# Hybrid convolution and retention encoder layer with feed-forward and final norm

A Trainium2 kernel in Tile, and a series of changes to it. Each change is traced through the code, then its result is given.

The kernel runs one encoder layer over 1024 tokens in eight blocks of 128, and it multiplies most float32 operands as high and low F32R parts with the three matmuls of `mm3`. Raw columns of `x` are split into the `hT` tiles and multiplied by `w_in` pieces scaled by `norm1_g`, while the row factor `r1` is applied when PSUM is emptied. The convolution accumulates 31 taps on the vector engine over the `glu` tiles, and retention handles each 128-token block with a decay mask, a carried state and a per-head RMS norm. The output projection adds both sides to `x` in `blk`, after which the feed-forward loops over groups of `w1` and `w2` and the final norm is stored. Pools with tagged slots hold the tiles, and Tile derives the semaphores between engines from their reads and writes.

## The reference

~~~python
import jax, jax.numpy as jnp
from jax import lax
import numpy as np
D_MODEL = 1024
BATCH = 1
SEQ = 1024
DEPTH = 1
CHUNK = 64
MIX_WIDTH = D_MODEL
CONV_WIDTH = MIX_WIDTH // 2
RET_WIDTH = MIX_WIDTH - CONV_WIDTH
RET_HEADS = 4
RET_HEAD_DIM = RET_WIDTH // RET_HEADS
CONV_KERNEL = 31
D_FF = 4 * D_MODEL
ROPE_BASE = 10000.0
EPS = 1e-6
IN_WIDTH = 2 * CONV_WIDTH + 4 * RET_WIDTH
kernel_name = "hybrid_conv_retention_encoder"
def rms_norm(x, g):
    xf = x.astype(jnp.float32)
    y = xf * lax.rsqrt(jnp.mean(xf * xf, axis=-1, keepdims=True) + EPS)
    return (y * g.astype(jnp.float32)).astype(x.dtype)
def layer_norm(x, g, b):
    xf = x.astype(jnp.float32)
    mu = jnp.mean(xf, axis=-1, keepdims=True)
    var = jnp.mean(jnp.square(xf - mu), axis=-1, keepdims=True)
    y = (xf - mu) * lax.rsqrt(var + EPS)
    return (y * g.astype(jnp.float32) + b.astype(jnp.float32)).astype(x.dtype)
def conv_group(u, w_dw, b_dw, ln_g, ln_b):
    a, gate = jnp.split(u, 2, axis=-1)
    h = a * jax.nn.sigmoid(gate)
    h = lax.conv_general_dilated(
        h, w_dw[:, None, :], window_strides=(1,),
        padding=[(CONV_KERNEL - 1, 0)],
        dimension_numbers=("NWC", "WIO", "NWC"),
        feature_group_count=CONV_WIDTH) + b_dw
    h = layer_norm(h, ln_g, ln_b)
    return jax.nn.silu(h)
def rotary(x, cos, sin):
    x1, x2 = jnp.split(x, 2, axis=-1)
    c = cos[None, :, None, :]
    s = sin[None, :, None, :]
    return jnp.concatenate([x1 * c - x2 * s, x1 * s + x2 * c], axis=-1)
def chunk_retention(q, k, v):
    b, s, h, d = q.shape
    n = s // CHUNK
    dt = q.dtype
    q = q.reshape(b, n, CHUNK, h, d)
    k = k.reshape(b, n, CHUNK, h, d)
    v = v.reshape(b, n, CHUNK, h, d)
    log_gamma = jnp.log(1.0 - jnp.exp2(-5.0 - jnp.arange(h, dtype=jnp.float32)))
    idx = jnp.arange(CHUNK, dtype=jnp.float32)
    dist = jnp.abs(idx[:, None] - idx[None, :])
    d_intra = jnp.exp(log_gamma[:, None, None] * dist[None]).astype(dt)
    w_key = jnp.exp(log_gamma[:, None] * (CHUNK - 1 - idx)[None]).astype(dt)
    w_qry = jnp.exp(log_gamma[:, None] * (idx + 1.0)[None]).astype(dt)
    g_chunk = jnp.exp(log_gamma * CHUNK).astype(dt)[None, :, None, None]
    scores = jnp.einsum("bnihd,bnjhd->bnhij", q, k) * d_intra
    o_intra = jnp.einsum("bnhij,bnjhe->bnihe", scores, v)
    kv = jnp.einsum("bnjhd,hj,bnjhe->nbhde", k, w_key, v)
    def step(state, kv_c):
        return state * g_chunk + kv_c, state
    _, s_prev = lax.scan(step, jnp.zeros((b, h, d, d), dt), kv)
    o_inter = jnp.einsum("bnihd,hi,nbhde->bnihe", q, w_qry, s_prev)
    return (o_intra + o_inter).reshape(b, s, h, d)
def retention_group(q, k, v, g, norm_g, cos, sin):
    b, s, _ = q.shape
    q = rotary(q.reshape(b, s, RET_HEADS, RET_HEAD_DIM), cos, sin)
    k = rotary(k.reshape(b, s, RET_HEADS, RET_HEAD_DIM), cos, sin) * (RET_HEAD_DIM ** -0.5)
    v = v.reshape(b, s, RET_HEADS, RET_HEAD_DIM)
    o = chunk_retention(q, k, v)
    o = rms_norm(o, norm_g.reshape(RET_HEADS, RET_HEAD_DIM))
    return o.reshape(b, s, RET_WIDTH) * jax.nn.silu(g)
def setup_inputs(seed: int = 0) -> dict:
    key = jax.random.key(seed)
    ks = jax.random.split(key, 16)
    f32 = jnp.float32
    nrm = lambda k, shape, scale: jax.random.normal(k, shape, f32) * scale
    return {
        "x": nrm(ks[0], (BATCH, SEQ, D_MODEL), 1.0),
        "norm1_g": 1.0 + nrm(ks[1], (DEPTH, D_MODEL), 0.02),
        "w_in": nrm(ks[2], (DEPTH, D_MODEL, IN_WIDTH), D_MODEL ** -0.5),
        "conv_w": nrm(ks[3], (DEPTH, CONV_KERNEL, CONV_WIDTH), CONV_KERNEL ** -0.5),
        "conv_b": nrm(ks[4], (DEPTH, CONV_WIDTH), 0.02),
        "conv_ln_g": 1.0 + nrm(ks[5], (DEPTH, CONV_WIDTH), 0.02),
        "conv_ln_b": nrm(ks[6], (DEPTH, CONV_WIDTH), 0.02),
        "ret_norm_g": 1.0 + nrm(ks[7], (DEPTH, RET_WIDTH), 0.02),
        "w_out": nrm(ks[8], (DEPTH, MIX_WIDTH, D_MODEL), MIX_WIDTH ** -0.5),
        "norm2_g": 1.0 + nrm(ks[9], (DEPTH, D_MODEL), 0.02),
        "w_ff1": nrm(ks[10], (DEPTH, D_MODEL, D_FF), D_MODEL ** -0.5),
        "w_ff2": nrm(ks[11], (DEPTH, D_FF, D_MODEL), D_FF ** -0.5),
        "final_g": 1.0 + nrm(ks[12], (D_MODEL,), 0.02),
    }
def reference(x, norm1_g, w_in, conv_w, conv_b, conv_ln_g, conv_ln_b, ret_norm_g,
              w_out, norm2_g, w_ff1, w_ff2, final_g):
    s = x.shape[1]
    pos = jnp.arange(s, dtype=jnp.float32)
    inv_freq = ROPE_BASE ** (-jnp.arange(0, RET_HEAD_DIM, 2, dtype=jnp.float32) / RET_HEAD_DIM)
    ang = pos[:, None] * inv_freq[None, :]
    cos = jnp.cos(ang).astype(x.dtype)
    sin = jnp.sin(ang).astype(x.dtype)
    split_at = [2 * CONV_WIDTH + i * RET_WIDTH for i in range(4)]
    for l in range(DEPTH):
        h = rms_norm(x, norm1_g[l])
        u = h @ w_in[l]
        u_conv, q, k, v, g = jnp.split(u, split_at, axis=-1)
        a_out = conv_group(u_conv, conv_w[l], conv_b[l], conv_ln_g[l], conv_ln_b[l])
        b_out = retention_group(q, k, v, g, ret_norm_g[l], cos, sin)
        x = x + jnp.concatenate([a_out, b_out], axis=-1) @ w_out[l]
        h = rms_norm(x, norm2_g[l])
        x = x + jnp.square(jax.nn.relu(h @ w_ff1[l])) @ w_ff2[l]
    return rms_norm(x, final_g)
_first_inputs = setup_inputs
def setup_inputs(seed=0):
    import zlib
    import numpy as np
    out = dict(_first_inputs(seed))
    spreads = {}
    factors = {'norm1_g': 2.859,
     'conv_b': 15.958,
     'conv_ln_g': 46.488,
     'conv_ln_b': 52.475,
     'ret_norm_g': 20.415,
     'norm2_g': 10.484,
     'final_g': 8.263}
    for name, (base, spread) in spreads.items():
        noise = np.random.default_rng([zlib.crc32(name.encode()), seed]).standard_normal(out[name].shape)
        drawn = base * np.exp(spread * noise) if base else spread * noise
        out[name] = __import__('jax').numpy.asarray(drawn.astype(out[name].dtype))
    for name, factor in factors.items():
        out[name] = (out[name] * factor).astype(out[name].dtype)
    return out
_narrow_inputs = setup_inputs
def setup_inputs(seed=0):
    out = dict(_narrow_inputs(seed))
    wider = {'conv_ln_g': 4.18, 'conv_ln_b': 3.82, 'ret_norm_g': 3.73, 'final_g': 3.23}
    for name, times in wider.items():
        mean = out[name].mean()
        out[name] = (mean + times * (out[name] - mean)).astype(out[name].dtype)
    return out
_drawn_inputs = setup_inputs
def setup_inputs(seed=0):
    import zlib
    import numpy as np
    out = dict(_drawn_inputs(seed))
    spreads = {}
    factors = {}
    for name, (base, spread) in spreads.items():
        noise = np.random.default_rng([zlib.crc32(name.encode()), seed]).standard_normal(out[name].shape)
        drawn = base * np.exp(spread * noise) if base else spread * noise
        out[name] = __import__('jax').numpy.asarray(drawn.astype(out[name].dtype))
    for name, factor in factors.items():
        out[name] = (out[name] * factor).astype(out[name].dtype)
    return out
~~~

## The kernel

This version passes the check below.

~~~python
from contextlib import ExitStack, contextmanager
import concourse.bass as bass
import concourse.tile as tile
from concourse import mybir
from concourse.masks import make_identity
from concourse._compat import with_exitstack
F32 = mybir.dt.float32
F32R = mybir.dt.float32r
BF16 = mybir.dt.bfloat16
AF = mybir.ActivationFunctionType
ALU = mybir.AluOpType
PSUM = bass.MemoryType.PSUM
P = 128
D = 1024
S = 1024
CW = 512
H = 4
KT = 31
PAD = KT - 1
CHUNK = 64
FF = 4096
EPS = 1e-6
ND = D // P
NB = S // P
NC = CW // P
NF = FF // P
HALF = 512
GB = 2
NG = NB // GB
@with_exitstack
def hybrid_layer_kernel(
    ctx: ExitStack,
    tc: tile.TileContext,
    x: bass.AP,
    x_cols: bass.AP,
    w_in: bass.AP,
    w_out: bass.AP,
    w1: bass.AP,
    w2: bass.AP,
    vecs: bass.AP,
    final_g: bass.AP,
    trig: bass.AP,
    decay: bass.AP,
    out: bass.AP,
):
    nc = tc.nc
    pool = lambda name, bufs, **kw: ctx.enter_context(tc.tile_pool(name=name, bufs=bufs, **kw))
    const = pool("const", 1)
    blkp = pool("blkp", NB)
    wp = pool("wp", 13)
    rawp = pool("rawp", 2)
    cp = pool("cp", 7)
    sp = pool("sp", 11)
    tiny = pool("tiny", 8)
    ps = pool("ps", 4, space=PSUM)
    pr = pool("pr", 4, space=PSUM)
    @contextmanager
    def background():
        kept = tc.cur_priority
        tc.cur_priority = kept + 1_000_000
        yield
        tc.cur_priority = kept
    ident = const.tile([P, P], F32, name="ident")
    make_identity(nc, ident)
    mhalf = const.tile([P, H], F32, name="mhalf")
    nc.gpsimd.memset(mhalf, -0.5)
    eps1 = const.tile([P, 1], F32, name="eps1")
    nc.gpsimd.memset(eps1, EPS)
    minus1 = const.tile([P, 1], F32, name="minus1")
    nc.gpsimd.memset(minus1, -1.0)
    NV = vecs.shape[1]
    vec = const.tile([P, NV], F32, name="vec")
    o = 0
    cols = {}
    for nm, n in (("n1", ND), ("n2", ND), ("lg", NC), ("lb", NC), ("rg", NC), ("cb", NC), ("cw", NC * KT)):
        cols[nm] = o
        o += n
    col = lambda nm, i: vec[:, cols[nm] + i : cols[nm] + i + 1]
    trg = const.tile([P, 2, NB, 64], F32, name="trg")
    dec = const.tile([P, H * P + 2 * H], F32, name="dec")
    mask = dec[:, 0 : H * P].rearrange("p (h t) -> p h t", h=H)
    vdec = dec[:, H * P : H * P + H]
    oeps = dec[:, H * P + H : H * P + 2 * H]
    gblk = [(1.0 - 2.0 ** (-5 - h)) ** P for h in range(H)]
    ordered = {mybir.EngineType.PE, mybir.EngineType.Activation, mybir.EngineType.DVE}
    def load_raw(src, spare=False):
        if spare:
            raw = cp.tile(list(src.shape), F32, tag="c", name="raw")
        else:
            raw = rawp.tile(list(src.shape), F32, tag="raw", name="raw")
        nc.sync.dma_start(raw, src)
        return raw
    def split(raw, scales, on_dve=False):
        w = wp.tile([P, 2] + list(raw.shape[1:]), F32R, tag="w", name="w")
        if scales is None:
            nc.scalar.activation(w[:, 0], raw, AF.Copy)
            nc.vector.tensor_tensor(w[:, 1], raw, w[:, 0].bitcast(F32), ALU.subtract)
        else:
            for i, s in enumerate(scales):
                if on_dve:
                    nc.vector.tensor_scalar(w[:, 0, i], raw[:, i], s, None, ALU.mult)
                else:
                    nc.scalar.activation(w[:, 0, i], raw[:, i], AF.Copy, scale=s)
                nc.vector.scalar_tensor_tensor(
                    w[:, 1, i], raw[:, i], s, w[:, 0, i].bitcast(F32), ALU.mult, ALU.subtract
                )
        return w
    def load_split(src, scales):
        return split(load_raw(src), scales)
    def mm3(acc, lh, ll, rh, rl, first, last):
        nc.tensor.matmul(acc, lhsT=lh, rhs=rh, start=first, stop=False)
        nc.tensor.matmul(acc, lhsT=lh, rhs=rl, start=False, stop=False)
        nc.tensor.matmul(acc, lhsT=ll, rhs=rh, start=False, stop=last)
    def rstd_of(var, scale, n=1):
        m = tiny.tile([P, H], F32, tag="m", name="m")
        nc.gpsimd.tensor_scalar(m[:, :n], var, scale, EPS, ALU.mult, ALU.add)
        r = tiny.tile([P, H], F32, tag="r", name="r")
        nc.gpsimd.tensor_tensor(r[:, :n], m[:, :n], mhalf[:, :n], ALU.pow)
        return r
    def mean_sq(src):
        tr = sp.tile([P, D], BF16, tag="s", name="trash")
        ss = tiny.tile([P, 1], F32, tag="ss1", name="ss")
        nc.scalar.activation(tr, src, AF.Square, scale=D**-0.5, accum_out=ss)
        return ss
    class Columns:
        def __init__(self):
            self.tiles = {}
        def new(self, h):
            for g in range(2):
                for k in range(2):
                    self.tiles[h, g, k] = wp.tile([P, 4, HALF], F32R, tag="w", name="cols")
        def quad(self, g, k, t):
            return self.tiles[t // 4, g, k][:, :, (t % 4) * P : (t % 4 + 1) * P]
        def block(self, d, k, t):
            return self.quad(d // 4, k, t)[:, d % 4]
        def half(self, d, k, h):
            return self.tiles[h, d // 4, k][:, d % 4]
    def columns_of(src, dst, t):
        if t % 4 == 0:
            dst.new(t // 4)
        for g in range(2):
            pt = pr.tile([P, 4, P], F32, tag="r", name="pt")
            for i in range(4):
                d = 4 * g + i
                nc.tensor.transpose(out=pt[:, i], in_=src[:, d * P : (d + 1) * P], identity=ident)
            split_evac(pt, dst.quad(g, 0, t), dst.quad(g, 1, t))
    def split_evac(src, hi, lo):
        nc.scalar.activation(hi, src, AF.Copy)
        nc.vector.tensor_tensor(lo, src, hi.bitcast(F32), ALU.subtract)
    blk = [blkp.tile([P, 2, CW], F32, tag="blk", name=f"blk{b}") for b in range(NB)]
    flat = lambda b: blk[b].rearrange("p n e -> p (n e)")
    hT = Columns()
    n1_of = lambda i: [col("n1", 2 * i), col("n1", 2 * i + 1)]
    def chunk_w(c):
        return [load_split(w_in[c, i], n1_of(i)) for i in range(ND // 2)]
    def proj_tokens(w, b, acc, d, first, last):
        lh = hT.block(d, 0, b)
        ll = hT.block(d, 1, b)
        mm3(acc, lh, ll, w[d // 2][:, 0, d % 2], w[d // 2][:, 1, d % 2], first, last)
    def bank(i):
        if i % 2:
            return pr.tile([P, HALF], F32, tag="r", name="acc")
        return ps.tile([P, HALF], F32, tag="mm", name="acc")
    def proj_group(w, blocks, i=0):
        accs = [bank(i) for _ in blocks]
        for d in range(ND):
            for a, b in zip(accs, blocks):
                proj_tokens(w, b, a, d, d == 0, d == ND - 1)
        return accs
    r1 = {}
    def evac_v(b, acc):
        nc.vector.scalar_tensor_tensor(
            blk[b][:, 0].rearrange("p (h e) -> p h e", h=H),
            acc.rearrange("p (h e) -> p h e", h=H),
            r1[b],
            vdec.unsqueeze(2).broadcast_to([P, H, P]),
            ALU.mult,
            ALU.mult,
        )
    def load_cols(t, parts=1):
        raw = cp.tile([P, ND, P], F32, tag="c", name="xcol")
        n = ND // parts
        for i in range(parts):
            nc.sync.dma_start(raw[:, i * n : (i + 1) * n], x_cols[t, :, i * n : (i + 1) * n])
        return raw
    def split_cols(raw, t):
        if t % 4 == 0:
            hT.new(t // 4)
        for g in range(2):
            split_evac(raw[:, 4 * g : 4 * g + 4], hT.quad(g, 0, t), hT.quad(g, 1, t))
    def stats(t):
        xt = cp.tile([P, D], F32, tag="c", name="xt")
        nc.sync.dma_start(xt, x[t * P : (t + 1) * P, :])
        r1[t] = const.tile([P, 1], F32, name=f"r1_{t}")
        m = tiny.tile([P, 1], F32, tag="nmr", name="m1")
        nc.gpsimd.tensor_tensor(m, mean_sq(xt), eps1, ALU.add)
        nc.gpsimd.tensor_tensor(r1[t], m, mhalf[:, 0:1], ALU.pow)
    raws = [rawp.tile([P, 2, CW], F32, tag="raw", name="raw")]
    xc = [cp.tile([P, ND, P], F32, tag="c", name="xcol")]
    nc.sync.dma_start(xc[0][:, 0:4], x_cols[0, :, 0:4])
    nc.sync.dma_start(vec, vecs)
    nc.sync.dma_start(raws[0][:, 0], w_in[0, 0][:, 0])
    nc.sync.dma_start(raws[0][:, 1], w_in[0, 0][:, 1])
    nc.sync.dma_start(xc[0][:, 4:8], x_cols[0, :, 4:8])
    raws.append(load_raw(w_in[0, 1]))
    raws += [load_raw(w_in[0, i], spare=True) for i in range(2, 4)]
    xc.append(load_cols(1))
    nc.sync.dma_start(dec, decay)
    with tc.manual_schedule(engines=ordered):
        split_cols(xc[0], 0)
        wv = [split(raws[i], n1_of(i)) for i in range(ND // 2)]
        acc0 = bank(0)
        for d in range(ND):
            proj_tokens(wv, 0, acc0, d, d == 0, d == ND - 1)
        split_cols(xc[1], 1)
    stats(0)
    for t in range(1, 4):
        if t > 1:
            split_cols(xc[t], t)
        xc.append(load_cols(t + 1))
        stats(t)
        acc = bank(0)
        for d in range(ND):
            proj_tokens(wv, t, acc, d, d == 0, d == ND - 1)
        evac_v(t - 1, acc0)
        acc0 = acc
    evac_v(3, acc0)
    for t in range(4, NB):
        if t > 4:
            xc.append(load_cols(t))
        split_cols(xc[t], t)
        stats(t)
    for b, acc in zip(range(4, 8), proj_group(wv, range(4, 8))):
        evac_v(b, acc)
    nc.sync.dma_start(trg, trig)
    ones = const.tile([P, P], F32, name="ones")
    nc.gpsimd.memset(ones, 1.0)
    r1_row = []
    for h in range(2):
        pb = pr.tile([P, 4, P], F32, tag="r", name="pb")
        for i in range(4):
            diag = sp.tile([P, P], F32, tag="s", name="diag")
            nc.gpsimd.tensor_scalar(diag, ident, r1[4 * h + i], None, ALU.mult)
            nc.tensor.matmul(pb[:, i], lhsT=ones, rhs=diag, start=True, stop=True)
        row = sp.tile([P, HALF], F32, tag="s", name="row")
        nc.scalar.activation(row, pb.rearrange("p i t -> p (i t)"), AF.Copy)
        r1_row.append(row)
    glu = []
    wc = [chunk_w(1)]
    for c in range(2):
        w = wc[c]
        for j in range(2):
            if j == 1:
                if c == 0:
                    wc.append(chunk_w(2))
                else:
                    wk = chunk_w(3)
            accs = [bank(j) for _ in range(4)]
            for d in range(ND):
                for q in range(2):
                    lo = (2 * j + q) * P
                    for h in range(2):
                        mm3(
                            accs[2 * q + h],
                            w[d // 2][:, 0, d % 2, lo : lo + P],
                            w[d // 2][:, 1, d % 2, lo : lo + P],
                            hT.half(d, 0, h),
                            hT.half(d, 1, h),
                            d == 0,
                            d == ND - 1,
                        )
            g = cp.tile([P, PAD + S], F32, tag="c", name="glu")
            nc.gpsimd.memset(g[:, 0:PAD], 0.0)
            for h in range(2):
                zg = sp.tile([P, HALF], F32, tag="s", name="zg")
                nc.vector.tensor_tensor(zg, accs[2 + h], r1_row[h], ALU.mult)
                sg = sp.tile([P, HALF], F32, tag="s", name="sg")
                nc.scalar.activation(sg, zg, AF.Sigmoid)
                sr = sp.tile([P, HALF], F32, tag="s", name="sr")
                nc.gpsimd.tensor_tensor(sr, sg, r1_row[h], ALU.mult)
                nc.vector.tensor_tensor(
                    g[:, PAD + h * HALF : PAD + (h + 1) * HALF], accs[h], sr, ALU.mult
                )
            glu.append(g)
    ys = []
    with background():
        for c in range(NC):
            y = cp.tile([P, S], F32, tag="c", name="y")
            tap = lambda k: col("cw", c * KT + k)
            nc.vector.tensor_scalar(y, glu[c][:, 0:S], tap(0), col("cb", c), ALU.mult, ALU.add)
            for k in range(1, KT):
                nc.vector.scalar_tensor_tensor(y, glu[c][:, k : k + S], tap(k), y, ALU.mult, ALU.add)
            ys.append(y)
    def rotary(b, acc, dst):
        a4 = acc.rearrange("p (h k f) -> p h k f", h=H, k=2)
        t1 = sp.tile([P, CW], F32, tag="s", name="t1")
        t2 = sp.tile([P, H, 2, 64], F32, tag="s", name="t2")
        cos = trg[:, 0, b].unsqueeze(1).broadcast_to([P, 2 * H, 64])
        sin = trg[:, 1, b].unsqueeze(1).broadcast_to([P, H, 64])
        nc.vector.scalar_tensor_tensor(
            t1.rearrange("p (k f) -> p k f", f=64), acc.rearrange("p (k f) -> p k f", f=64), r1[b], cos, ALU.mult, ALU.mult
        )
        for k in range(2):
            nc.vector.scalar_tensor_tensor(t2[:, :, k], a4[:, :, 1 - k], r1[b], sin, ALU.mult, ALU.mult)
        t14 = t1.rearrange("p (h k f) -> p h k f", h=H, k=2)
        d4 = dst.rearrange("p (h k f) -> p h k f", h=H, k=2)
        nc.vector.tensor_tensor(d4[:, :, 0], t14[:, :, 0], t2[:, :, 0], ALU.subtract)
        nc.vector.tensor_tensor(d4[:, :, 1], t14[:, :, 1], t2[:, :, 1], ALU.add)
    w = wk
    for g in range(2):
        if g == 1:
            wq = chunk_w(4)
        for b, acc in zip(range(4 * g, 4 * g + 4), proj_group(w, range(4 * g, 4 * g + 4), g)):
            rotary(b, acc, blk[b][:, 1])
    state = [None]
    def rotated(b, acc):
        qr = sp.tile([P, CW], F32, tag="s", name="qr")
        rotary(b, acc, qr)
        return qr
    def retention(b, qr):
        v = blk[b][:, 0].rearrange("p (h e) -> p h e", h=H)
        k = blk[b][:, 1].rearrange("p (h e) -> p h e", h=H)
        pk = pr.tile([P, H, P], F32, tag="r", name="pk")
        for h in range(H):
            nc.tensor.transpose(out=pk[:, h], in_=k[:, h], identity=ident)
        kT = sp.tile([P, H, P], F32, tag="s", name="kT")
        nc.scalar.activation(kT, pk, AF.Copy)
        pq = pr.tile([P, H, P], F32, tag="r", name="pq")
        for h in range(H):
            nc.tensor.transpose(out=pq[:, h], in_=qr[:, h * P : (h + 1) * P], identity=ident)
        qT = sp.tile([P, H, P], F32, tag="s", name="qT")
        nc.scalar.activation(qT, pq, AF.Copy)
        psc = pr.tile([P, H, P], F32, tag="r", name="psc")
        for h in range(H):
            nc.tensor.matmul(psc[:, h], lhsT=kT[:, h], rhs=qT[:, h], start=True, stop=True)
        sT = sp.tile([P, H, P], F32, tag="s", name="sT")
        nc.vector.tensor_tensor(sT, psc, mask, ALU.mult)
        po = pr.tile([P, H, P], F32, tag="r", name="po")
        for h in range(H):
            nc.tensor.matmul(po[:, h], lhsT=sT[:, h], rhs=v[:, h], start=True, stop=state[0] is None)
            if state[0] is not None:
                nc.tensor.matmul(po[:, h], lhsT=qT[:, h], rhs=state[0][:, h], start=False, stop=True)
        if b < NB - 1:
            pkv = pr.tile([P, H, P], F32, tag="r", name="pkv")
            for h in range(H):
                nc.tensor.matmul(pkv[:, h], lhsT=k[:, h], rhs=v[:, h], start=True, stop=True)
            new = sp.tile([P, H, P], F32, tag="s", name="state")
            if state[0] is None:
                nc.scalar.activation(new, pkv, AF.Copy)
            else:
                for h in range(H):
                    nc.vector.scalar_tensor_tensor(
                        new[:, h], state[0][:, h], gblk[h], pkv[:, h], ALU.mult, ALU.add
                    )
            state[0] = new
        ss = tiny.tile([P, H], F32, tag="ss", name="sso")
        tr = sp.tile([P, H, P], BF16, tag="s", name="trash")
        for h in range(H):
            nc.scalar.activation(tr[:, h], po[:, h], AF.Square, scale=P**-0.5, accum_out=ss[:, h : h + 1])
        m = tiny.tile([P, H], F32, tag="m", name="mo")
        nc.gpsimd.tensor_tensor(m, ss, oeps, ALU.add)
        r = tiny.tile([P, H], F32, tag="r", name="ro")
        nc.gpsimd.tensor_tensor(r, m, mhalf, ALU.pow)
        for h in range(H):
            nc.scalar.activation(v[:, h], po[:, h], AF.Copy, scale=r[:, h : h + 1])
    waiting = []
    for g in range(NG):
        if g == NG - 1:
            wg = chunk_w(5)
        blocks = range(GB * g, GB * g + GB)
        accs = proj_group(wq, blocks)
        for b, qr in waiting:
            retention(b, qr)
        waiting = [(b, rotated(b, acc)) for b, acc in zip(blocks, accs)]
    def load_wo(first, scales):
        return [
            load_split(w_out[first + c].unsqueeze(1), [col("rg", c)] if scales else None) for c in range(NC)
        ]
    for g in range(NG):
        if g == NG - 1:
            wo = load_wo(NC, True)
        blocks = range(GB * g, GB * g + GB)
        accs = proj_group(wg, blocks)
        for b, qr in waiting:
            retention(b, qr)
        waiting = []
        for b, acc in zip(blocks, accs):
            sg = sp.tile([P, CW], F32, tag="s", name="sg")
            nc.scalar.activation(sg, acc, AF.Silu, scale=r1[b])
            nc.vector.tensor_tensor(blk[b][:, 0], blk[b][:, 0], sg, ALU.mult)
    def out_proj(wo, mh, ml):
        accs = []
        for n in range(2):
            acc = ps.tile([P, HALF], F32, tag="mm", name="acc")
            for c in range(NC):
                mm3(
                    acc, mh[:, c], ml[:, c],
                    wo[c][:, 0, 0, n * HALF : (n + 1) * HALF],
                    wo[c][:, 1, 0, n * HALF : (n + 1) * HALF],
                    c == 0, c == NC - 1,
                )
            accs.append(acc)
        return accs
    def split_tiles(src):
        mh = sp.tile([P, NC, P], F32R, tag="s", name="mh")
        ml = sp.tile([P, NC, P], F32R, tag="s", name="ml")
        split_evac(src, mh, ml)
        return mh, ml
    def ret_side(b):
        xr = [sp.tile([P, HALF], F32, tag="s", name="xr") for _ in range(2)]
        for n in range(2):
            nc.sync.dma_start(xr[n], x[b * P : (b + 1) * P, n * HALF : (n + 1) * HALF])
        pt = pr.tile([P, NC, P], F32, tag="r", name="pt")
        for c in range(NC):
            nc.tensor.transpose(out=pt[:, c], in_=blk[b][:, 0, c * P : (c + 1) * P], identity=ident)
        return split_tiles(pt), xr
    normed, sides = {}, {}
    def conv_norm(b):
        py = pr.tile([P, NC, P], F32, tag="r", name="py")
        for c in range(NC):
            nc.tensor.transpose(out=py[:, c], in_=ys[c][:, b * P : (b + 1) * P], identity=ident)
        st = tiny.tile([P, 6], F32, tag="st", name="st")
        nc.vector.bn_stats(st, py.rearrange("p c e -> p (c e)"))
        mv = tiny.tile([P, 2], F32, tag="mv", name="mv")
        nc.vector.bn_aggr(mv, st)
        r = rstd_of(mv[:, 1:2], 1.0)
        yn = sp.tile([P, CW], F32, tag="s", name="yn")
        nmr = tiny.tile([P, 1], F32, tag="nmr", name="nmr")
        nc.gpsimd.tensor_scalar(nmr, mv[:, 0:1], r[:, 0:1], -1.0, ALU.mult, ALU.mult)
        nc.scalar.activation(
            yn, py.rearrange("p c e -> p (c e)"), AF.Identity, bias=nmr[:, 0:1], scale=r[:, 0:1]
        )
        normed[b] = yn
    def conv_side(b):
        yn = normed.pop(b)
        pt = pr.tile([P, NC, P], F32, tag="r", name="pt")
        for c in range(NC):
            nc.tensor.transpose(out=pt[:, c], in_=yn[:, c * P : (c + 1) * P], identity=ident)
        a = sp.tile([P, NC, P], F32, tag="s", name="a")
        for c in range(NC):
            nc.scalar.activation(a[:, c], pt[:, c], AF.Silu, bias=col("lb", c), scale=col("lg", c))
        sides[b] = split_tiles(a)
    rsides = {}
    for b in range(2):
        rsides[b] = ret_side(b)
    for b in range(NB):
        if b + 2 < NB:
            rsides[b + 2] = ret_side(b + 2)
        if b == NB - 2:
            woa = load_wo(0, False)
        if b >= NB - 3:
            conv_norm(b - (NB - 3))
        if b >= NB - 2:
            conv_side(b - (NB - 2))
        (mh, ml), xr = rsides.pop(b)
        for n, acc in enumerate(out_proj(wo, mh, ml)):
            nc.vector.tensor_tensor(blk[b][:, n], acc, xr[n], ALU.add)
    h2T = Columns()
    r2 = {}
    for b in range(NB):
        if b + 3 < NB:
            conv_norm(b + 3)
        if b + 2 < NB:
            conv_side(b + 2)
        if b >= 1:
            columns_of(flat(b - 1), h2T, b - 1)
        for n, acc in enumerate(out_proj(woa, *sides.pop(b))):
            nc.vector.tensor_tensor(blk[b][:, n], acc, blk[b][:, n], ALU.add)
        r2[b] = const.tile([P, 1], F32, name=f"r2_{b}")
        m = tiny.tile([P, 1], F32, tag="nmr", name="m2")
        nc.gpsimd.tensor_tensor(m, mean_sq(flat(b)), eps1, ALU.add)
        nc.gpsimd.tensor_tensor(r2[b], m, minus1, ALU.pow)
    hid = {}
    def load_split1(f):
        return split(load_raw(w1[f]), [col("n2", d) for d in range(ND)])
    def ff1_half(f, w, h):
        acc = pr.tile([P, HALF], F32, tag="r", name="acc1")
        for d in range(ND):
            mm3(
                acc, w[:, 0, d], w[:, 1, d],
                h2T.half(d, 0, h),
                h2T.half(d, 1, h),
                d == 0, d == ND - 1,
            )
        rl = sp.tile([P, HALF], F32, tag="s", name="rl")
        nc.scalar.activation(rl, acc, AF.Relu)
        sq = sp.tile([P, HALF], F32, tag="s", name="sq")
        nc.vector.scalar_tensor_tensor(sq, acc, 0.0, rl, ALU.max, ALU.mult)
        hi, lo = hid[f]
        sl = slice(h * HALF, (h + 1) * HALF)
        split_evac(sq, hi[:, sl], lo[:, sl])
    def new_hid(f):
        hid[f] = (
            cp.tile([P, S], F32R, tag="c", name="hid_h"),
            cp.tile([P, S], F32R, tag="c", name="hid_l"),
        )
    def ff1(f):
        w = load_split1(f)
        new_hid(f)
        for h in range(2):
            ff1_half(f, w, h)
    fg = [sp.tile([P, HALF], F32, tag="s", name="fg") for _ in range(2)]
    for n in range(2):
        nc.sync.dma_start(fg[n], final_g[n * HALF : (n + 1) * HALF].partition_broadcast(P))
    def ff2_piece(w, fs, b, lo, hi):
        acc = ps.tile([P, hi - lo], F32, tag="mm", name="acc2")
        for i, f in enumerate(fs):
            h, l = hid[f]
            mm3(
                acc, h[:, b * P : (b + 1) * P], l[:, b * P : (b + 1) * P],
                w[i][:, 0, 0, lo:hi],
                w[i][:, 1, 0, lo:hi],
                i == 0, i == len(fs) - 1,
            )
        xb = flat(b)[:, lo:hi]
        nc.vector.scalar_tensor_tensor(xb, acc, r2[b], xb, ALU.mult, ALU.add)
        return xb
    def w2_of(fs):
        return [load_split(w2[f].unsqueeze(1), None) for f in fs]
    def ff2(fs):
        w = w2_of(fs)
        for b in range(NB):
            for n in range(2):
                ff2_piece(w, fs, b, n * HALF, (n + 1) * HALF)
    def store(b, r, x0=None):
        for n in range(2):
            ot = sp.tile([P, HALF], F32, tag="s", name="ot")
            if n == 0 and x0 is not None:
                nc.scalar.activation(ot, x0, AF.Copy, scale=r)
            else:
                nc.vector.scalar_tensor_tensor(ot, blk[b][:, n], r, fg[n], ALU.mult, ALU.mult)
            nc.sync.dma_start(out[b * P : (b + 1) * P, n * HALF : (n + 1) * HALF], ot)
    def ff2_last(fs):
        w = w2_of(fs)
        rs = []
        for b in range(NB):
            last = b == NB - 1
            cuts = [0, HALF, D - HALF // 2, D] if last else [0, HALF, D]
            var = eps1
            for i, (lo, hi) in enumerate(zip(cuts, cuts[1:])):
                xb = ff2_piece(w, fs, b, lo, hi)
                tr = sp.tile([P, HALF], BF16, tag="s", name="trash")
                ss = tiny.tile([P, 1], F32, tag="ss1", name="ss")
                nc.scalar.activation(tr[:, : hi - lo], xb, AF.Square, scale=D**-0.5, accum_out=ss)
                more = tiny.tile([P, 1], F32, tag="nmr", name="var")
                nc.gpsimd.tensor_tensor(more, var, ss, ALU.add)
                var = more
                if i == 0 and b > 0:
                    store(b - 1, rs[b - 1])
                if last and i == 0:
                    x0 = sp.tile([P, HALF], F32, tag="s", name="x0")
                    nc.gpsimd.tensor_tensor(x0, xb, fg[0], ALU.mult)
            r = tiny.tile([P, 1], F32, tag="r1", name="r")
            nc.gpsimd.tensor_tensor(r, var, mhalf[:, 0:1], ALU.pow)
            rs.append(r)
        store(NB - 1, r, x0)
    ws = [load_split1(f) for f in range(2)]
    for f in range(2):
        new_hid(f)
    for h in range(2):
        for f in range(2):
            ff1_half(f, ws[f], h)
            if h == 0:
                if f == 0:
                    columns_of(flat(NB - 1), h2T, NB - 1)
    cuts = [0] + list(range(3, NF - 3, 2)) + [NF - 3, NF]
    groups = [list(range(a, b)) for a, b in zip(cuts, cuts[1:])]
    for f in groups[0][2:]:
        ff1(f)
    for i, fs in enumerate(groups[:-1]):
        nxt = groups[i + 1]
        if i > 0:
            ff1(nxt[0])
        ff2(fs)
        for f in nxt[i > 0 :]:
            ff1(f)
    ff2_last(groups[-1])
def _constants():
    import numpy as np
    e = -np.arange(0, P, 2, dtype=np.float64) / P
    inv = (10000.0**e).astype(np.float32)
    ang = (np.arange(S, dtype=np.float32)[:, None] * inv[None, :]).astype(np.float32).astype(np.float64)
    trig = np.stack([np.cos(ang), np.sin(ang)]).astype(np.float32)
    trig = trig.reshape(2, NB, P, 64).transpose(2, 0, 1, 3)
    lg = np.log(1.0 - 2.0 ** (-5.0 - np.arange(H)))
    i = np.arange(P, dtype=np.float64)
    s, t = i[:, None], i[None, :]
    d = np.where(s // CHUNK == t // CHUNK, np.abs(t - s), t - s)
    seen = (s // CHUNK) <= (t // CHUNK)
    dec = np.zeros((P, H * P + 2 * H))
    for h in range(H):
        dec[:, h * P : (h + 1) * P] = np.where(seen, np.exp(lg[h] * (d - (P - 1 - s) - (t + 1))), 0.0)
        dec[:, H * P + h] = np.exp(lg[h] * (P - 1 - i))
        dec[:, H * P + H + h] = EPS * P * np.exp(-2.0 * lg[h] * (i + 1))
    return np.ascontiguousarray(trig), dec.astype(np.float32)
def kernel(x, norm1_g, w_in, conv_w, conv_b, conv_ln_g, conv_ln_b, ret_norm_g, w_out, norm2_g, w_ff1, w_ff2, final_g):
    import numpy as np
    import concourse.bacc as bacc
    from concourse.bass_utils import run_bass_kernel_spmd as run
    pcol = lambda v: np.asarray(v).reshape(-1, P).T
    wi = np.asarray(w_in)[0]
    q0 = 2 * CW
    chunks = [wi[:, q0 + 2 * CW : q0 + 3 * CW]]
    for c in range(2):
        for_a = [wi[:, (2 * c + j) * P : (2 * c + j + 1) * P] for j in range(2)]
        for_g = [wi[:, CW + (2 * c + j) * P : CW + (2 * c + j + 1) * P] for j in range(2)]
        chunks.append(np.concatenate([for_a[0], for_g[0], for_a[1], for_g[1]], axis=1))
    chunks += [wi[:, q0 + CW : q0 + 2 * CW], wi[:, q0 : q0 + CW], wi[:, q0 + 3 * CW : q0 + 4 * CW]]
    trig, decay = _constants()
    cw = np.asarray(conv_w)[0].T.reshape(NC, P, KT).transpose(1, 0, 2).reshape(P, NC * KT)
    arrays = {
        "x": np.asarray(x)[0],
        "x_cols": np.asarray(x)[0].reshape(NB, P, ND, P).transpose(0, 3, 2, 1),
        "w_in": np.stack(chunks).reshape(6, ND // 2, 2, P, CW).transpose(0, 1, 3, 2, 4),
        "w_out": np.asarray(w_out)[0].reshape(2 * NC, P, D),
        "w1": np.asarray(w_ff1)[0].reshape(ND, P, NF, P).transpose(2, 1, 0, 3),
        "w2": np.asarray(w_ff2)[0].reshape(NF, P, D),
        "vecs": np.concatenate(
            [pcol(norm1_g), pcol(norm2_g), pcol(conv_ln_g), pcol(conv_ln_b), pcol(ret_norm_g), pcol(conv_b), cw], axis=1
        ),
        "final_g": np.asarray(final_g),
        "trig": trig,
        "decay": decay,
    }
    nc = bacc.Bacc("TRN2", target_bir_lowering=False, num_devices=1)
    ins, args = {}, []
    for name, a in arrays.items():
        a = np.ascontiguousarray(a)
        ins[f"in_{name}_dram"] = a
        args.append(nc.dram_tensor(f"in_{name}_dram", a.shape, mybir.dt.from_np(a.dtype), kind="ExternalInput").ap())
    args.append(nc.dram_tensor("out_0_dram", (S, D), F32, kind="ExternalOutput").ap())
    with tile.TileContext(nc) as tc:
        hybrid_layer_kernel(tc, *args)
    r = run(nc, [ins], core_ids=[0])
    return r.results[0]["out_0_dram"].reshape(1, S, D)
~~~

## The check

Each version is built for the chip and then run in the instruction-level simulator with its race detector on. The run must end, and the outputs must be finite and agree with the reference within bounds. A version can fail by a data race (a PSUM bank conflict among them), a semaphore race, a deadlock, NaN or inf, wrong values, a read of memory that it has not written, or a refusal by the build. The simulator fills memory that was never written with NaN and refuses most reads of bytes that still belong to an earlier tile. Tile gives a tile its slot at its first write; tiles of one tag take their slots in the order in which the code first writes them, while other ready work may be reordered; a deadlock over slots is found when the kernel is built.

## Change 1, to the kernel above

This one passes the check and is taken as given; a later change starts from it.

~~~diff
--- before.py
+++ after.py
@@ -90,27 +90,25 @@
             raw = rawp.tile(list(src.shape), F32, tag="raw", name="raw")
         nc.sync.dma_start(raw, src)
         return raw
-    def split(raw, scales, on_dve=False):
+    def split(raw, scales, rows=False):
         w = wp.tile([P, 2] + list(raw.shape[1:]), F32R, tag="w", name="w")
-        if scales is None:
-            nc.scalar.activation(w[:, 0], raw, AF.Copy)
-            nc.vector.tensor_tensor(w[:, 1], raw, w[:, 0].bitcast(F32), ALU.subtract)
-        else:
-            for i, s in enumerate(scales):
-                if on_dve:
-                    nc.vector.tensor_scalar(w[:, 0, i], raw[:, i], s, None, ALU.mult)
-                else:
-                    nc.scalar.activation(w[:, 0, i], raw[:, i], AF.Copy, scale=s)
+        for i in range(raw.shape[1]) if rows or scales else [slice(None)]:
+            if scales is None:
+                nc.scalar.activation(w[:, 0, i], raw[:, i], AF.Copy)
+                nc.vector.tensor_tensor(w[:, 1, i], raw[:, i], w[:, 0, i].bitcast(F32), ALU.subtract)
+            else:
+                nc.scalar.activation(w[:, 0, i], raw[:, i], AF.Copy, scale=scales[i])
                 nc.vector.scalar_tensor_tensor(
-                    w[:, 1, i], raw[:, i], s, w[:, 0, i].bitcast(F32), ALU.mult, ALU.subtract
+                    w[:, 1, i], raw[:, i], scales[i], w[:, 0, i].bitcast(F32), ALU.mult, ALU.subtract
                 )
         return w
     def load_split(src, scales):
         return split(load_raw(src), scales)
+    pe_log, tap_log = [], []
     def mm3(acc, lh, ll, rh, rl, first, last):
         nc.tensor.matmul(acc, lhsT=lh, rhs=rh, start=first, stop=False)
         nc.tensor.matmul(acc, lhsT=lh, rhs=rl, start=False, stop=False)
-        nc.tensor.matmul(acc, lhsT=ll, rhs=rh, start=False, stop=last)
+        pe_log.append(nc.tensor.matmul(acc, lhsT=ll, rhs=rh, start=False, stop=last))
     def rstd_of(var, scale, n=1):
         m = tiny.tile([P, H], F32, tag="m", name="m")
         nc.gpsimd.tensor_scalar(m[:, :n], var, scale, EPS, ALU.mult, ALU.add)
~~~

## Change 2, to the kernel above

~~~diff
--- before.py
+++ after.py
@@ -77,11 +77,10 @@
         o += n
     col = lambda nm, i: vec[:, cols[nm] + i : cols[nm] + i + 1]
     trg = const.tile([P, 2, NB, 64], F32, name="trg")
-    dec = const.tile([P, H * P + 2 * H], F32, name="dec")
+    dec = const.tile([P, H * P + 2 * NB * H], F32, name="dec")
     mask = dec[:, 0 : H * P].rearrange("p (h t) -> p h t", h=H)
-    vdec = dec[:, H * P : H * P + H]
-    oeps = dec[:, H * P + H : H * P + 2 * H]
-    gblk = [(1.0 - 2.0 ** (-5 - h)) ** P for h in range(H)]
+    vdec = dec[:, H * P : H * P + NB * H].rearrange("p (b h) -> p b h", b=NB)
+    oeps = dec[:, H * P + NB * H :].rearrange("p (b h) -> p b h", b=NB)
     ordered = {mybir.EngineType.PE, mybir.EngineType.Activation, mybir.EngineType.DVE}
     def load_raw(src, spare=False):
         if spare:
@@ -150,9 +149,8 @@
     blk = [blkp.tile([P, 2, CW], F32, tag="blk", name=f"blk{b}") for b in range(NB)]
     flat = lambda b: blk[b].rearrange("p n e -> p (n e)")
     hT = Columns()
-    n1_of = lambda i: [col("n1", 2 * i), col("n1", 2 * i + 1)]
     def chunk_w(c):
-        return [load_split(w_in[c, i], n1_of(i)) for i in range(ND // 2)]
+        return [load_split(w_in[c, i], None) for i in range(ND // 2)]
     def proj_tokens(w, b, acc, d, first, last):
         lh = hT.block(d, 0, b)
         ll = hT.block(d, 1, b)
@@ -173,7 +171,7 @@
             blk[b][:, 0].rearrange("p (h e) -> p h e", h=H),
             acc.rearrange("p (h e) -> p h e", h=H),
             r1[b],
-            vdec.unsqueeze(2).broadcast_to([P, H, P]),
+            vdec[:, b].unsqueeze(2).broadcast_to([P, H, P]),
             ALU.mult,
             ALU.mult,
         )
@@ -183,11 +181,13 @@
         for i in range(parts):
             nc.sync.dma_start(raw[:, i * n : (i + 1) * n], x_cols[t, :, i * n : (i + 1) * n])
         return raw
-    def split_cols(raw, t):
-        if t % 4 == 0:
+    def split_cols(raw, t, ds=range(ND)):
+        if t % 4 == 0 and ds[0] == 0:
             hT.new(t // 4)
-        for g in range(2):
-            split_evac(raw[:, 4 * g : 4 * g + 4], hT.quad(g, 0, t), hT.quad(g, 1, t))
+        for d in ds:
+            hi, lo = hT.block(d, 0, t), hT.block(d, 1, t)
+            nc.scalar.activation(hi, raw[:, d], AF.Copy, scale=col("n1", d))
+            nc.vector.scalar_tensor_tensor(lo, raw[:, d], col("n1", d), hi.bitcast(F32), ALU.mult, ALU.subtract)
     def stats(t):
         xt = cp.tile([P, D], F32, tag="c", name="xt")
         nc.sync.dma_start(xt, x[t * P : (t + 1) * P, :])
@@ -207,8 +207,10 @@
     xc.append(load_cols(1))
     nc.sync.dma_start(dec, decay)
     with tc.manual_schedule(engines=ordered):
-        split_cols(xc[0], 0)
-        wv = [split(raws[i], n1_of(i)) for i in range(ND // 2)]
+        split_cols(xc[0], 0, range(4))
+        wv = [split(raws[0], None)]
+        split_cols(xc[0], 0, range(4, 8))
+        wv += [split(raws[i], None) for i in range(1, ND // 2)]
         acc0 = bank(0)
         for d in range(ND):
             proj_tokens(wv, 0, acc0, d, d == 0, d == ND - 1)
@@ -287,7 +289,7 @@
         for c in range(NC):
             y = cp.tile([P, S], F32, tag="c", name="y")
             tap = lambda k: col("cw", c * KT + k)
-            nc.vector.tensor_scalar(y, glu[c][:, 0:S], tap(0), col("cb", c), ALU.mult, ALU.add)
+            nc.scalar.activation(y, glu[c][:, 0:S], AF.Identity, bias=col("cb", c), scale=tap(0))
             for k in range(1, KT):
                 nc.vector.scalar_tensor_tensor(y, glu[c][:, k : k + S], tap(k), y, ALU.mult, ALU.add)
             ys.append(y)
@@ -313,6 +315,7 @@
         for b, acc in zip(range(4 * g, 4 * g + 4), proj_group(w, range(4 * g, 4 * g + 4), g)):
             rotary(b, acc, blk[b][:, 1])
     state = [None]
+    pstate = pr.tile([P, H, P], F32, tag="r", name="pstate")
     def rotated(b, acc):
         qr = sp.tile([P, CW], F32, tag="s", name="qr")
         rotary(b, acc, qr)
@@ -341,24 +344,18 @@
             if state[0] is not None:
                 nc.tensor.matmul(po[:, h], lhsT=qT[:, h], rhs=state[0][:, h], start=False, stop=True)
         if b < NB - 1:
-            pkv = pr.tile([P, H, P], F32, tag="r", name="pkv")
             for h in range(H):
-                nc.tensor.matmul(pkv[:, h], lhsT=k[:, h], rhs=v[:, h], start=True, stop=True)
-            new = sp.tile([P, H, P], F32, tag="s", name="state")
-            if state[0] is None:
-                nc.scalar.activation(new, pkv, AF.Copy)
-            else:
-                for h in range(H):
-                    nc.vector.scalar_tensor_tensor(
-                        new[:, h], state[0][:, h], gblk[h], pkv[:, h], ALU.mult, ALU.add
-                    )
-            state[0] = new
+                nc.tensor.matmul(
+                    pstate[:, h], lhsT=k[:, h], rhs=v[:, h], start=b == 0, stop=b == NB - 2, skip_group_check=True
+                )
+            state[0] = sp.tile([P, H, P], F32, tag="s", name="state")
+            nc.scalar.activation(state[0], pstate, AF.Copy)
         ss = tiny.tile([P, H], F32, tag="ss", name="sso")
         tr = sp.tile([P, H, P], BF16, tag="s", name="trash")
         for h in range(H):
             nc.scalar.activation(tr[:, h], po[:, h], AF.Square, scale=P**-0.5, accum_out=ss[:, h : h + 1])
         m = tiny.tile([P, H], F32, tag="m", name="mo")
-        nc.gpsimd.tensor_tensor(m, ss, oeps, ALU.add)
+        nc.gpsimd.tensor_tensor(m, ss, oeps[:, b], ALU.add)
         r = tiny.tile([P, H], F32, tag="r", name="ro")
         nc.gpsimd.tensor_tensor(r, m, mhalf, ALU.pow)
         for h in range(H):
@@ -587,11 +584,12 @@
     s, t = i[:, None], i[None, :]
     d = np.where(s // CHUNK == t // CHUNK, np.abs(t - s), t - s)
     seen = (s // CHUNK) <= (t // CHUNK)
-    dec = np.zeros((P, H * P + 2 * H))
+    dec = np.zeros((P, H * P + 2 * NB * H))
     for h in range(H):
         dec[:, h * P : (h + 1) * P] = np.where(seen, np.exp(lg[h] * (d - (P - 1 - s) - (t + 1))), 0.0)
-        dec[:, H * P + h] = np.exp(lg[h] * (P - 1 - i))
-        dec[:, H * P + H + h] = EPS * P * np.exp(-2.0 * lg[h] * (i + 1))
+        for b in range(NB):
+            dec[:, H * P + b * H + h] = np.exp(lg[h] * (P - 1 - i - P * b))
+            dec[:, H * P + (NB + b) * H + h] = EPS * P * np.exp(-2.0 * lg[h] * (P * b + i + 1))
     return np.ascontiguousarray(trig), dec.astype(np.float32)
 def kernel(x, norm1_g, w_in, conv_w, conv_b, conv_ln_g, conv_ln_b, ret_norm_g, w_out, norm2_g, w_ff1, w_ff2, final_g):
     import numpy as np
~~~

The change moves the `n1` gain from weights to `split_cols`, makes `vdec` and `oeps` per block, accumulates retention state in the PSUM tile `pstate`, and starts each `y` on the scalar engine. Two things are to be checked: whether each head's slice of `pstate` sums every block's product under these start flags, and whether `mask`, `vdec` and `oeps` give in-block and carried terms one common row factor.

`pstate` is `[P, H, P]` in F32, 2048 bytes per partition, which is one PSUM bank. With `start=b == 0`, block 0 issues four starting matmuls, one per head. The Trainium skill's PSUM page says that a first matmul clears the written bits of its whole bank, not the data. After head 3's start only head 3's bits stand, so in block 1 heads 0 to 2 overwrite block 0's product instead of adding to it.

`vdec` now holds `np.exp(lg[h] * (P - 1 - i - P * b))`, while the mask keeps `d - (P - 1 - s) - (t + 1)`. For block 1 the in-block exponent is `d - (t + 1) - 128`, so the row factor left over is `t + 129`, the one `oeps` uses. The term carried from block 0 has exponent `127 - s`. With that row factor it becomes `t - s + 256`, where the true distance is `t - s + 128`.

Carried terms are therefore short by `lg * 128`, a factor of about 0.017 for head 0 and 0.61 for head 3. This is met first, in block 1: the state copied after block 0 still holds all four products, and the overwrite reaches outputs only from block 2.

Verdict: it gives wrong values.

Result: the version gave wrong values.

~~~text
output 0 (1, 1024, 1024): relative error 2.357e-01 (under 2e-2 is asked for); farthest at (0, 772, 625): 6.30512809753418 for -11.419082641601562
~~~

## Change 3, on top of change 1

~~~diff
--- before.py
+++ after.py
@@ -243,7 +243,7 @@
         row = sp.tile([P, HALF], F32, tag="s", name="row")
         nc.scalar.activation(row, pb.rearrange("p i t -> p (i t)"), AF.Copy)
         r1_row.append(row)
-    glu = []
+    glu, marks = [], []
     wc = [chunk_w(1)]
     for c in range(2):
         w = wc[c]
@@ -280,14 +280,17 @@
                     g[:, PAD + h * HALF : PAD + (h + 1) * HALF], accs[h], sr, ALU.mult
                 )
             glu.append(g)
+            marks.append(len(pe_log))
     ys = []
     with background():
         for c in range(NC):
             y = cp.tile([P, S], F32, tag="c", name="y")
             tap = lambda k: col("cw", c * KT + k)
-            nc.vector.tensor_scalar(y, glu[c][:, 0:S], tap(0), col("cb", c), ALU.mult, ALU.add)
+            nc.scalar.activation(y, glu[c][:, 0:S], AF.Identity, bias=col("cb", c), scale=tap(0))
             for k in range(1, KT):
-                nc.vector.scalar_tensor_tensor(y, glu[c][:, k : k + S], tap(k), y, ALU.mult, ALU.add)
+                tap_log.append(
+                    nc.vector.scalar_tensor_tensor(y, glu[c][:, k : k + S], tap(k), y, ALU.mult, ALU.add)
+                )
             ys.append(y)
     def rotary(b, acc, dst):
         a4 = acc.rearrange("p (h k f) -> p h k f", h=H, k=2)
~~~

The change computes the convolution's first tap with a scalar-engine `AF.Identity` activation instead of a vector `tensor_scalar`, and records the later taps in `tap_log` and log lengths in `marks`. Two things are to be checked: whether the activation with `scale=tap(0)` and `bias=col("cb", c)` yields the same starting `y`, and whether each `y` can get its `cp` slot at that first write without a circular wait.

The activation reads `glu[c][:, 0:S]` with `scale=tap(0)` and `bias=col("cb", c)`, both `[P, 1]` columns of `vec`. The Trainium skill's ScalarE page gives an activation as the function of scale times input plus bias, and `AF.Identity` returns that value. The result is tap 0 times `glu[c]` plus the bias of each channel, which is what the loop over `range(1, KT)` has to start from. The lambda `tap` is called inside the pass that defines it, so it sees the current `c`. Tap 1 reads `y` on the vector engine, and Tile orders that read after the activation's write.

`cp` has 7 slots. The four `glu` tiles are first written before any `y`, so `y` 0, 1 and 2 take the other three slots. `y` 3 needs the slot of a `glu` tile, and that of `glu[0]` is free after the 30th vector tap of `y` 0. Those taps read only `glu[0]`, `vec` and `y` 0. The next tiles of tag `c` are the `hid` pairs, which no tap reads, so the waits form no circle.

`tap_log` and `marks` receive return values and list lengths only.

Verdict: it passes the check.

Result: the version passed the check.

## Change 4, to the kernel above

~~~diff
--- before.py
+++ after.py
@@ -183,11 +183,13 @@
         for i in range(parts):
             nc.sync.dma_start(raw[:, i * n : (i + 1) * n], x_cols[t, :, i * n : (i + 1) * n])
         return raw
-    def split_cols(raw, t):
-        if t % 4 == 0:
+    def split_cols(raw, t, ds=range(ND)):
+        if t % 4 == 0 and ds[0] == 0:
             hT.new(t // 4)
-        for g in range(2):
-            split_evac(raw[:, 4 * g : 4 * g + 4], hT.quad(g, 0, t), hT.quad(g, 1, t))
+        for d in ds:
+            hi, lo = hT.block(d, 0, t), hT.block(d, 1, t)
+            nc.scalar.activation(hi, raw[:, d], AF.Copy, scale=col("n1", d))
+            nc.vector.scalar_tensor_tensor(lo, raw[:, d], col("n1", d), hi.bitcast(F32), ALU.mult, ALU.subtract)
     def stats(t):
         xt = cp.tile([P, D], F32, tag="c", name="xt")
         nc.sync.dma_start(xt, x[t * P : (t + 1) * P, :])
@@ -207,8 +209,10 @@
     xc.append(load_cols(1))
     nc.sync.dma_start(dec, decay)
     with tc.manual_schedule(engines=ordered):
-        split_cols(xc[0], 0)
-        wv = [split(raws[i], n1_of(i)) for i in range(ND // 2)]
+        split_cols(xc[0], 0, range(4))
+        wv = [split(raws[0], None)]
+        split_cols(xc[0], 0, range(4, 8))
+        wv += [split(raws[i], None) for i in range(1, ND // 2)]
         acc0 = bank(0)
         for d in range(ND):
             proj_tokens(wv, 0, acc0, d, d == 0, d == ND - 1)
~~~

The change makes `split_cols` scale each column block by `n1` over a chosen range, splits block 0 in two halves, and prepares the `wv` weights without scales. Two things are to be checked: whether `hT.new` allocates the tiles once before both halves of block 0 are written, and whether every projection that reads `hT` has the `n1` gain applied exactly once across its columns and weights.

For block 0 the first call passes `range(4)`, so `t % 4 == 0 and ds[0] == 0` holds and `hT.new(0)` creates the four tiles. The second call passes `range(4, 8)`, whose `ds[0]` is 4, so it creates none and fills blocks 4 to 7 of the same tiles. The calls for later blocks use the default range and reach `hT.new` once more, at `t` equal to 4. The allocation is in order.

Each block of `hT` now holds `x` times `col("n1", d)` as a high and a low part. The value weights come from `split(raws[i], None)`, so the value projection has the gain once. The other five projections take their weights from `chunk_w(1)` to `chunk_w(5)`, and that function still calls `load_split(w_in[c, i], n1_of(i))`. Their products with `hT` hold the gain twice.

The check draws `norm1_g` near 2.859, so the convolution input and gate, the keys, the queries and the retention gate are about 2.86 times too large. The input of `AF.Sigmoid` and that of the retention gate's `AF.Silu` are scaled likewise, which no later norm removes, and the output is wrong.

Verdict: it gives wrong values.

Result: the version gave wrong values.

~~~text
output 0 (1, 1024, 1024): relative error 5.591e-01 (under 2e-2 is asked for); farthest at (0, 76, 386): 1.527329683303833 for 27.105308532714844
~~~
